# A change to a kernel

A Trainium2 kernel in raw Bass. Each change is traced through the code before it is run; then its result is given, and at the end why.

## The inputs

From the reference program:

~~~python
D_MODEL = 1024
BATCH = 1
SEQ = 1024
DEPTH = 1
PLE_DIM = 256
RWKV_WIDTH = 512
RWKV_HEAD = 64
RWKV_HEADS = RWKV_WIDTH // RWKV_HEAD
DECAY_LORA = 64
AAA_LORA = 64
GATE_LORA = 128
GMLP_WIDTH = D_MODEL - RWKV_WIDTH
GMLP_HEADS = 8
GMLP_HEAD = GMLP_WIDTH // GMLP_HEADS
CHUNK = 128
D_FF = 2816
RMS_EPS = 1e-6
LN_EPS = 1e-5
GN_EPS = 64e-5
RWKV_COLS = 3 * RWKV_WIDTH + DECAY_LORA + AAA_LORA + GATE_LORA
IN_COLS = RWKV_COLS + 2 * GMLP_WIDTH
RWKV_SPLITS = (RWKV_WIDTH, 2 * RWKV_WIDTH, 3 * RWKV_WIDTH,
               3 * RWKV_WIDTH + DECAY_LORA, 3 * RWKV_WIDTH + DECAY_LORA + AAA_LORA)
kernel_name = 'hybrid_rwkv7_chunked_gmlp_macaron_ple'
~~~

The reference program's inputs, by name, type and shape:

~~~text
x: float32 [1, 1024, 1024]
p: float32 [1, 1, 1024, 256]
norm_ffn1: float32 [1, 1024]
ffn1_w1: float32 [1, 1024, 2816]
ffn1_w3: float32 [1, 1024, 2816]
ffn1_w2: float32 [1, 2816, 1024]
norm_mix: float32 [1, 1024]
w_in: float32 [1, 1024, 2816]
shift_mu: float32 [1, 1792]
rwkv_w0: float32 [1, 512]
rwkv_w_decay: float32 [1, 64, 512]
rwkv_a0: float32 [1, 512]
rwkv_w_aaa: float32 [1, 64, 512]
rwkv_w_gate: float32 [1, 128, 512]
rwkv_k_k: float32 [1, 512]
rwkv_k_a: float32 [1, 512]
rwkv_r_k: float32 [1, 8, 64]
rwkv_gn_g: float32 [1, 512]
rwkv_gn_b: float32 [1, 512]
sgu_ln_g: float32 [1, 512]
sgu_ln_b: float32 [1, 512]
sgu_w_s: float32 [1, 8, 128, 128]
sgu_b_s: float32 [1, 8, 128]
w_out: float32 [1, 1024, 1024]
norm_ffn2: float32 [1, 1024]
ffn2_w1: float32 [1, 1024, 2816]
ffn2_w3: float32 [1, 1024, 2816]
ffn2_w2: float32 [1, 2816, 1024]
norm_ple: float32 [1, 1024]
w_ple_gate: float32 [1, 1024, 1024]
w_ple: float32 [1, 256, 1024]
norm_final: float32 [1024]
~~~

## The kernel

This version passes the check below. Parts that the changes do not touch are left out, as marked.

~~~python
from contextlib import ExitStack
import numpy as np
import concourse.bass as bass
from concourse import mybir
F32 = mybir.dt.float32
F32R = mybir.dt.float32r
U32 = mybir.dt.uint32
ALU = mybir.AluOpType
ACT = mybir.ActivationFunctionType
AX_X = mybir.AxisListType.X
P = 128
NB = 512
# ... lines 13 to 19 left out
        self.name, self.iters, self.body, self.first = name, iters, body, first_unit
# ... lines 21 to 30 left out
def build(nc, io, out):
    x, p = io["x"], io["p"]
    T, D = x.shape[1], x.shape[2]
    F = io["ffn1_w1"].shape[2]
    KD = D // P
    HALVES = T // NB
# ... lines 37 to 40 left out
    IN_COLS = io["w_in"].shape[2]
    assert D == UNIT and HALVES == 2 and FT % 2 == 0 and IN_COLS % (2 * P) == 0
    stages, unit = {}, 0
    for name, iters, body, ring, start, raw_ring, width in (
        ("ffn1", FT // 2, 6, SPLIT_SLOTS, 0, RAW_SLOTS, UNIT),
        ("w_in", IN_COLS // P // 2, 2, 2, 0, 2, UNIT),
        ("w_out", KD // 2, 2, 2, 0, 2, UNIT),
        ("ffn2", FT // 2, 6, SPLIT_SLOTS, 2, RAW_SLOTS, UNIT),
# ... lines 49 to 59 left out
    ZT = IN_COLS // P
# ... lines 61 to 63 left out
    with ExitStack() as ctx:
# ... lines 65 to 70 left out
        hT = sb("hT", [P, KD, T])
# ... lines 72 to 83 left out
        NORMS = ("ffn1", "mix", "ffn2", "ple", "final")
# ... lines 85 to 98 left out
        sq = sb("sq", [P, 4, NB])
# ... lines 100 to 105 left out
        with ExitStack() as ffn_phase:
# ... lines 107 to 109 left out
            hid = sb("hid", [P, 2, NB], F32, ffn_phase)
# ... lines 111 to 117 left out
        assert HALVES * NB == T
# ... lines 119 to 215 left out
        raw_ready = {n: [sem(f"raw_ready_{n}{i}") for i in range(s.raw_ring)] for n, s in stages.items()}
        high_done = sem("high_done")
        w_split = sem("w_split")
        w_free = sem("w_free")
        const_ready = sem("const_ready")
        made = sem("made")
        x_ready = [sem(f"x_ready{i}") for i in range(TT // 2)]
        x_turned = sem("x_turned")
        vecs_turned = sem("vecs_turned")
        vecs_ready = sem("vecs_ready")
        x_used_act = sem("x_used_act")
        x_used_dve = sem("x_used_dve")
        tiles = HALVES * KD
        SUMMED_BY_POOL = ("ffn1", "mix", "ple")
        NORM_PER = dict(squared=tiles, summed=tiles, spread=HALVES, rooted=HALVES, inverted=HALVES,
                        high=tiles, ready=tiles)
        norm = {k: sem(f"norm_{k}") for k in NORM_PER}
# ... lines 233 to 239 stand in the diff
        ffn = {}
        for n in ("ffn1", "ffn2"):
            ffn[n] = {k: sem(f"{n}_{k}") for k in
                      ("up", "scaled", "silued", "banks_free", "product", "high", "hid_ready", "down", "added")}
        pT = {k: sem(f"p_{k}") for k in ("loaded", "turned", "high", "ready")}
        gate = {k: sem(f"gate_{k}") for k in ("done", "scaled", "sigmoid", "product", "added")}
        gain_ready = sem("gain_ready")
        fin = {k: sem(f"result_{k}") for k in ("turned", "copied", "stored0", "stored1", "stored2", "stored3")}
        def items(last):
            return [(0, 0), (1, 0), (0, 1), (1, 1)] if last else [(0, 0), (0, 1), (1, 0), (1, 1)]
        def frees(m, last):
            return (1 if m >= 2 else 0) if last else m % 2
        if True:
            win = {k: sem(f"w_in_{k}") for k in ("done", "copied")}
            z_stored = [sem("z_stored0"), sem("z_stored1")]
            mix_consts = sem("mix_consts")
            mix_made = sem("mix_made")
            ws_turned = sem("ws_turned")
            ws_placed = sem("ws_placed")
            y_high = sem("y_high")
# ... lines 260 to 264 left out
            z_scratch = nc.dram_tensor("z_scratch", (ZT * P, T + 1), F32, kind="Internal").ap()
            PER = dict(
# ... lines 267 to 270 left out
                v_norm=1, v_affine=2, mixed=1, mixed_b=1, sgu=1,
# ... lines 272 to 280 left out
        io_w = {"ffn1": ("ffn1_w1", "ffn1_w3", "ffn1_w2"), "ffn2": ("ffn2_w1", "ffn2_w3", "ffn2_w2")}
# ... lines 282 to 290 left out
        def _(sp):
# ... lines 292 to 300 left out
            def load_u_and_v(c):
                sp.dma_start(gc[:], z_scratch[SHIFTED * P:ZT * P, bass.ds(c * C + 1, C)]
                             .rearrange("(k p) c -> p k c", p=P)).then_inc(ev["g_loaded"], 16)
            def load_chunk(c):
# ... lines 305 to 307 left out
                if isinstance(c, int):
                    for j in range(2):
                        sp.wait_ge(z_stored[j], 16 * (1 + ZT // 2))
                sp.wait_ge(ev["sgu"], at("sgu", c - 1))
                load_u_and_v(c)
            for s in stages.values():
                if s.name == "w_out":
                    for j in range(2):
                        sp.wait_ge(z_stored[j], 16 * (1 + SHIFTED // 2))
# ... lines 317 to 319 left out
                with sp.Fori(0, s.iters) as i:
                    for j in range(s.body):
                        u = i * s.body + (s.first + j)
                        sp.wait_ge(w_split, u + (1 + RAW_SLOTS - s.raw_ring))
                        slot = s.raw_at(j)
                        dst = raw[:, slot:slot + UNIT]
# ... lines 326 to 330 left out
                        if s.name == "gate":
                            sp.dma_start(
                                raw[:, slot + UNIT:slot + s.unit].rearrange("p (k c) -> p k c", c=P),
# ... lines 334 to 337 left out
                sp.wait_ge(fin[f"stored{t}"], 16 * (TT // 4))
        @block.gpsimd
        def _(pool):
            pool.sem_inc(w_split, RAW_SLOTS)
            pool.memset(ident[:], 0.0).then_inc(made, 1)
            pool.memset(ones[:], 1.0).then_inc(made, 1)
            pool.memset(inv_width[:], 1.0 / D).then_inc(made, 1)
            pool.memset(zero[:], 0.0).then_inc(made, 1)
            pool.memset(neg_half[:], -0.5).then_inc(made, 1)
            pool.memset(rms_eps[:], 1e-6).then_inc(made, 1)
            pool.wait_ge(made, 6)
            pool.affine_select(out=ident[:], in_=ident[:], compare_op=ALU.not_equal, fill=1.0,
                               base=0, pattern=[[-1, P]], channel_multiplier=1).then_inc(made, 1)
            if True:
                for k, n in PER.items():
                    pool.sem_inc(ev[k], 2 * n)
            NORM_OF = {"ffn1": "ffn1", "w_in": "mix", "gate": "ple"}
            def norm_part(name):
# ... lines 356 to 361 stand in the diff
                        else:
                            pool.wait_ge(norm["summed"], in_norm(name, "summed", n))
                            pool.tensor_tensor(sums[:, h, :], sums[:, h, :], sq[:, n % 4, :],
                                               ALU.add).then_inc(norm["summed"], 1)
            def mix_constants():
                pool.wait_ge(ffn["ffn1"]["added"], 4 + stages["ffn1"].iters * 2 * KD)
                pool.memset(zout[:, :, 0:1], 0.0).then_inc(mix_made, 1)
                pool.wait_ge(mix_consts, 16 * MIX_CONSTS)
                rk = VECTORS["rwkv_r_k"]
                pool.tensor_tensor(rk_heads[:], vecs[:, rk:rk + KR].unsqueeze(2).to_broadcast([P, KR, 2]),
                                   head_cols.unsqueeze(1).to_broadcast([P, KR, 2]),
                                   ALU.mult).then_inc(mix_made, 1)
                ka = VECTORS["rwkv_k_a"]
                pool.tensor_tensor(ka_rest[:], ones[:].to_broadcast([P, KR]), vecs[:, ka:ka + KR],
                                   ALU.subtract).then_inc(mix_made, 1)
            def shift(c, tiles, k):
                n = tiles.stop - tiles.start
                mu0 = VECTORS["shift_mu"]
                mu = vecs[:, mu0 + tiles.start:mu0 + tiles.stop].unsqueeze(2).to_broadcast([P, n, C])
                pool.tensor_tensor(zs[:, tiles, :], zc[:, tiles, 0:C], zc[:, tiles, 1:C + 1],
                                   ALU.subtract).then_inc(ev["shifted"], 1)
                pool.wait_ge(ev["shifted"], at("shifted", c, k + 1))
                pool.tensor_tensor(zs[:, tiles, :], zs[:, tiles, :], mu, ALU.mult).then_inc(ev["shifted"], 1)
                pool.wait_ge(ev["shifted"], at("shifted", c, k + 2))
                pool.tensor_tensor(zs[:, tiles, :], zs[:, tiles, :], zc[:, tiles, 1:C + 1],
                                   ALU.add).then_inc(ev["shifted"], 1)
            def wide(name, k=KR):
                v = VECTORS[name]
                return vecs[:, v:v + k].unsqueeze(2).to_broadcast([P, k, C])
            def pool_lora(c):
                pool.wait_ge(ev["z_loaded"], at("z_loaded", c))
                pool.wait_ge(ev["a_raw"], at("a_raw", c - 1))
                shift(c, slice(LORA, SHIFTED), 0)
            def pool_v_rs(c):
                pool.wait_ge(ev["v_ve"], at("v_ve", c))
                pool.tensor_tensor(v_rs[:], v_mv[:, 1:2], neg_half[:], ALU.pow).then_inc(ev["v_rs"], 1)
            def pool_front(c, first=False):
                pool.wait_ge(ev["nat_turned"], at("nat_turned", c - 1))
                pool.wait_ge(ev["pr_ready"], at("pr_ready", c - 1))
                pool.wait_ge(ev["k_ready"], at("k_ready", c - 1))
                shift(c, slice(0, LORA), 3)
# ... lines 403 to 410 stand in the diff
                pool.tensor_tensor(kkT[:], kz, wide("rwkv_k_k"), ALU.mult).then_inc(ev["kk_raw"], 1)
                pool.wait_ge(ev["kk_raw"], at("kk_raw", c, 1))
                pool.tensor_tensor(tmpT[:], kkT[:], kkT[:], ALU.mult).then_inc(ev["kk_raw"], 1)
                if not first:
                    pool_v_rs(c)
# ... lines 416 to 421 stand in the diff
                pool.tensor_tensor(kpT[:], kpT[:], ka_rest[:].unsqueeze(2).to_broadcast([P, KR, C]),
                                   ALU.add).then_inc(ev["kp"], 1)
                pool.wait_ge(ev["kp"], at("kp", c, 2))
                pool.tensor_tensor(kpT[:], kpT[:], kz, ALU.mult).then_inc(ev["kp"], 1)
# ... lines 426 to 433 stand in the diff
                pool.tensor_tensor(vn[:], vn[:], ln_b[:], ALU.add).then_inc(ev["v_affine"], 1)
            def head_wide(x):
                return x.unsqueeze(2).to_broadcast([P, G, HD])
            def heads(x):
                return x.rearrange("p (h d) -> p h d", d=HD)
            def pool_tail(c, par):
                pool.wait_ge(ev["var"], at("var", c))
                pool.tensor_tensor(var[:], var[:], neg_half[:].to_broadcast([P, G]), ALU.pow).then_inc(ev["y_rs"], 1)
                pool.wait_ge(ev["y_rs"], at("y_rs", c))
                pool.tensor_tensor(heads(yc[:]), heads(yc[:]), head_wide(var[:]), ALU.mult).then_inc(ev["y_fin"], 1)
                for k, (op, other) in enumerate(((ALU.mult, gn_g), (ALU.add, gn_b), (ALU.add, bv),
                                                 (ALU.mult, g_nat[par]))):
                    pool.wait_ge(ev["y_fin"], at("y_fin", c, k + 1))
                    pool.tensor_tensor(yc[:], yc[:], other[:], op).then_inc(ev["y_fin"], 1)
            def pool_rest(c, par, first, last):
                if not last:
                    pool_lora(c + 1)
# ... lines 451 to 507 left out
        def _(pe):
            pe.sem_inc(w_free, SPLIT_SLOTS)
# ... lines 510 to 513 left out
            def half(h):
                return slice(h * NB, (h + 1) * NB)
            def turn_vecs():
                pe.wait_ge(const_ready, 16 * len(VECTORS))
                pe.transpose(psum[:, 0, 0:n_rows], vec_rows[:], ident[0:n_rows, 0:n_rows]).then_inc(vecs_turned, 1)
            def turn_x(h):
                for t in range(h * (TT // 2), (h + 1) * (TT // 2)):
                    if t % 2 == 0:
                        pe.wait_ge(x_ready[t // 2], 16)
                    for q in range(2):
                        if t >= 2:
                            pe.wait_ge(x_used_dve if q == 0 else x_used_act, t - 1)
                        for k in range(4):
                            m = pe.transpose(psum[:, 4 + 2 * (t % 2) + q, k * P:(k + 1) * P],
                                             xs[:, t, (4 * q + k) * P:(4 * q + k + 1) * P], ident[:])
                        m.then_inc(x_turned, 1)
            def spread_sums(name, h):
                if name == "ffn1" and h == 0:
                    pe.wait_ge(x_used_dve, TT)
                    pe.wait_ge(x_used_act, TT)
                if name in ("mix", "ple"):
                    s = ffn["ffn1" if name == "mix" else "ffn2"]
# ... lines 536 to 541 stand in the diff
                          start=True, stop=True).then_inc(norm["spread"], 1)
            def ready(name, h, k):
                pe.wait_ge(norm["ready"], in_norm(name, "ready", h * KD + k + 1))
            def ffn_products(name, st):
                s = ffn[name]
                pe.sem_inc(s["banks_free"], 2)
                pe.sem_inc(s["added"], 4)
                def group(i, first):
                    for f in range(2):
                        for h in range(HALVES):
                            for w in range(2):
                                u = 2 * f + w
                                if h == 0:
                                    pe.wait_ge(w_split, i * 6 + (st.first + u + 1 + RAW_SLOTS))
                                bank = 2 * h + w
                                if w == 0:
                                    pe.wait_ge(s["banks_free"], i * 4 + (2 * f + h + 1))
                                for k in range(KD):
                                    if first and f == 0 and w == 0:
                                        ready(name, h, k)
                                    m = products(psum[:, bank, :], st.split_at(u) + k * P,
                                                 aH[:, k, half(h)], aL[:, k, half(h)],
# ... lines 564 to 576 stand in the diff
                        pe.wait_ge(s["hid_ready"], i * 4 + (3 + h))
                        for d in range(KD):
                            bank = 4 + (h * KD + d) % 4
                            pe.wait_ge(s["added"], i * (2 * KD) + (h * KD + d + 1))
                            for f in range(2):
                                m = products(psum[:, bank, :], st.split_at(4 + f) + d * P,
                                             hidH[:, f, half(h)], hidL[:, f, half(h)],
                                             f == 0, f == 1)
                            m.then_inc(s["down"], 1)
                group(0, True)
                with pe.Fori(1, st.iters) as i:
                    group(i, False)
            def turn_p():
                pe.wait_ge(pT["loaded"], 16)
                for t in range(TT):
                    if t >= 2:
                        pe.wait_ge(pT["ready"], t - 1)
                    for k in range(KP):
# ... lines 595 to 597 left out
            def gate_products(st):
                pe.sem_inc(gate["added"], 2)
                def group(i, first, last):
                    for m, (j, h) in enumerate(items(last)):
# ... lines 602 to 604 left out
                        for k in range(KD):
                            if first and j == 0:
                                ready("ple", h, k)
                            products(psum[:, 2 * (m % 2), :], w + k * P, aH[:, k, half(h)],
                                     aL[:, k, half(h)], k == 0, k == KD - 1)
                        for k in range(KP):
                            mm_ = products(psum[:, 2 * (m % 2) + 1, :], w + UNIT + k * P,
                                           pTH[:, k, half(h)], pTL[:, k, half(h)],
                                           k == 0, k == KP - 1)
                        mm_.then_inc(gate["done"], 1)
                        if first and j == 0:
                            spread_sums("ple", h)
# ... lines 617 to 622 left out
            def result_sums(h):
                pe.wait_ge(tile_summed, in_tiles("final", tiles - (2 if h == 0 else 0)))
# ... lines 625 to 627 left out
                m.then_inc(norm["spread"], 1)
            def turn_result():
                pe.wait_ge(norm["rooted"], in_norm("final", "rooted", 1))
                for t in range(TT):
                    if t == TT // 2:
                        result_sums(1)
                    for q in range(2):
# ... lines 635 to 637 left out
                        for k in range(4):
                            m = pe.transpose(psum[:, bank, k * P:(k + 1) * P],
                                             hT[:, 4 * q + k, t * P:(t + 1) * P], ident[:])
                        m.then_inc(fin["turned"], 1)
            def w_in_products(st):
                pe.sem_inc(win["copied"], 4)
                def group(i, first):
                    for j in range(2):
                        pe.wait_ge(w_split, i * 2 + (st.first + j + 1 + RAW_SLOTS))
                        for h in range(HALVES):
                            n = 2 * j + h
                            pe.wait_ge(win["copied"], i * 4 + (n + 1))
                            for k in range(KD):
                                if first and j == 0:
                                    ready("mix", h, k)
                                m = products(psum[:, n, :], st.split_at(j) + k * P, aH[:, k, half(h)],
                                             aL[:, k, half(h)], k == 0, k == KD - 1)
                            m.then_inc(win["done"], 1)
                            if first and j == 0:
                                spread_sums("mix", h)
# ... lines 658 to 662 left out
            def w_out_products(st):
                pe.sem_inc(w_out_added, 4)
                def group(i, first, last):
                    for n, (j, h) in enumerate(items(first or last)):
                        pe.wait_ge(w_split, i * 2 + (st.first + j + 1 + RAW_SLOTS))
                        pe.wait_ge(w_out_added, i * 4 + (n + 1))
                        for k in range(KD):
                            if first and j == 0:
                                pe.wait_ge(y_split, h * KD + k + 1)
                            m = products(psum[:, n, :], st.split_at(j) + k * P, aH[:, k, half(h)],
                                         aL[:, k, half(h)], k == 0, k == KD - 1)
# ... lines 674 to 691 left out
            def head_at(slot):
                return 2 * (slot % 4) + slot // 4
# ... lines 694 to 697 left out
            def pe_front(piece, c, par, rwkv=True, sgu=True):
                if piece == 0 and rwkv:
# ... lines 700 to 710 left out
                if piece == 1 and rwkv:
# ... lines 712 to 717 left out
                if piece == 1 and sgu:
                    pe.wait_ge(ev["gelu"], at("gelu", c))
                    pe.wait_ge(ev["sgu"], at("sgu", c - 1))
# ... lines 721 to 724 left out
                if piece == 2 and rwkv:
# ... lines 726 to 730 left out
                if piece == 3 and rwkv:
# ... lines 732 to 736 left out
                if piece == 4 and sgu:
# ... lines 738 to 741 left out
                if piece == 5 and rwkv:
# ... lines 743 to 757 left out
            def pe_rest(c, par, first, last):
# ... lines 759 to 797 left out
                for slot in range(G):
                    h = head_at(slot)
                    mm(psum[:, 6 + h % 2, cols(h // 2)], pr[rows(h), h // 2, 0, :], state[rows(h), h // 2, :],
                       slot % 4 == 0, False)
                for slot in range(G):
                    h = head_at(slot)
                    m = mm(psum[:, 6 + h % 2, cols(h // 2)], mq[:, slot, 0, :], v_nat[:, cols(h)],
                           False, slot % 4 == 3)
                m.then_inc(ev["gmk"], 1)
                for lev in range(LEVELS):
# ... lines 808 to 821 left out
                    if not last:
                        pe_front(lev, c + 1, 1 - par)
# ... lines 824 to 836 left out
                for slot in range(G):
                    h = head_at(slot)
                    m = mm(psum[:, h % 2, cols(h // 2)], xq[:, slot, 0, :], gv[:, cols(h)])
# ... lines 840 to 847 left out
                for slot in range(G):
                    h = head_at(slot)
                    m = mm(psum[:, 4 + h % 2, cols(h // 2)], xq[:, slot, 1, :], u_nat[:, cols(h)],
                           False, slot % 4 == 3)
                m.then_inc(ev["y_raw"], 1)
            def turn_b_and_k(c):
                pe.wait_ge(ev["b_ready"], at("b_ready", c))
                pe.wait_ge(ev["k_ready"], at("k_ready", c))
                for bank, src in ((2, bT), (3, kT)):
                    for k in range(KR):
                        m = pe.transpose(psum[:, bank, k * P:(k + 1) * P], src[:, k, :], ident[:])
                    m.then_inc(ev["nat_turned"], 1)
            def pe_outputs_start(pr):
                for slot in range(G):
                    h = head_at(slot)
                    mm(psum[:, 4 + h % 2, cols(h // 2)], pr[rows(h), h // 2, 1, :], state[rows(h), h // 2, :],
                       slot % 4 == 0, False)
                for slot in range(G):
                    h = head_at(slot)
                    mm(psum[:, 4 + h % 2, cols(h // 2)], mq[:, slot, 1, :], v_nat[:, cols(h)], False, False)
                for h in range(G):
                    mm(psum[rows(h), 7, (h // 2) * HD:(h // 2 + 1) * HD], k_nat[:, cols(h)], v_nat[:, cols(h)],
                       h < 2, False)
# ... lines 871 to 880 stand in the diff
                    for b in range(2):
                        pe_rest(i * 2 + (1 + b), 1 - b, False, False)
                pe_rest(CHUNKS - 1, 1, False, True)
            pe.wait_ge(made, 7)
            turn_x(0)
            turn_vecs()
            ffn_products("ffn1", stages["ffn1"])
            w_in_products(stages["w_in"])
            pe_mix()
            w_out_products(stages["w_out"])
            ffn_products("ffn2", stages["ffn2"])
            gate_products(stages["gate"])
            turn_result()
        @block.scalar
        def _(act):
            def half(h):
                return slice(h * NB, (h + 1) * NB)
            def load_x():
# ... lines 899 to 912 left out
            def place_x(h):
                for t in range(h * (TT // 2), (h + 1) * (TT // 2)):
                    act.wait_ge(x_turned, 2 * t + 2)
                    act.activation(hT[:, 4:8, t * P:(t + 1) * P],
                                   psum[:, 4 + 2 * (t % 2) + 1, :].rearrange("p (k c) -> p k c", c=P),
                                   ACT.Copy).then_inc(x_used_act, 1)
            def high(name, gain, h, k):
                act.activation(aH[:, k, half(h)], hT[:, k, half(h)], ACT.Copy,
                               scale=vecs[:, gain + k:gain + k + 1]).then_inc(norm["high"], 1)
            def square(name, h, k):
                n = h * KD + k
                if n >= 4:
                    act.wait_ge(norm["summed"], in_norm(name, "summed", n - 3))
                act.activation(sq[:, n % 4, :], hT[:, k, half(h)], ACT.Square).then_inc(norm["squared"], 1)
            def highs(name, gain, h, final, squares=True):
                for k in range(KD):
                    final(h, k)
                    high(name, gain, h, k)
                    if squares:
                        square(name, h, k)
            def root(name, h):
                act.wait_ge(norm["spread"], in_norm(name, "spread", h + 1))
                act.activation(rs[:, h, :], psum[:, 4 + h, :], ACT.Sqrt, bias=rms_eps[:]).then_inc(norm["rooted"], 1)
            def hidden(name, st):
                s = ffn[name]
                def group(i, first):
                    for f in range(2):
                        for h in range(HALVES):
# ... lines 941 to 946 left out
                            act.activation(hidH[:, f, half(h)], hid[:, h, :], ACT.Copy).then_inc(s["high"], 1)
# ... lines 948 to 959 left out
            def gate_sigmoid(st):
                act.wait_ge(ffn["ffn2"]["added"], 4 + st_ffn2.iters * 2 * KD)
# ... lines 962 to 973 left out
            def load_mix_consts():
                act.wait_ge(ffn["ffn1"]["added"], 4 + stages["ffn1"].iters * 2 * KD)
# ... lines 976 to 989 left out
            def store_z(st):
                for j in range(2):
                    act.sem_inc(z_stored[j], 16)
                act.wait_ge(mix_made, 1)
                with act.Fori(0, st.iters) as i:
                    for j in range(2):
                        act.wait_ge(z_stored[j], i * 16 + 16)
                        act.sem_inc(zout_free, 1)
                        act.wait_ge(win["copied"], i * 4 + (4 + 2 * j + 2))
                        act.dma_start(z_scratch[bass.ds(i * 2 * P + j * P, P), :],
                                      zout[:, j, :]).then_inc(z_stored[j], 16)
# ... lines 1001 to 1007 left out
            def act_front(piece, c, par):
                if piece == 0:
# ... lines 1010 to 1019 left out
                if piece == 1:
# ... lines 1021 to 1023 left out
                if piece == 2:
# ... lines 1025 to 1030 left out
                    def tiles(x):
                        return x.rearrange("p (b k) c -> p b k c", k=2)
                    act.activation(tiles(e_in[:]), incl, ACT.Exp).then_inc(ev["exps"], 1)
                    act.activation(tiles(e_ex[:]), excl, ACT.Exp).then_inc(ev["exps"], 1)
                    act.activation(tiles(e_neg[:]), incl, ACT.Exp, scale=-1.0).then_inc(ev["exps"], 1)
# ... lines 1036 to 1092 left out
            def act_mix():
                act_inputs(0)
                for piece in range(6):
                    act_front(piece, 0, 0)
                    if piece == 1:
# ... lines 1098 to 1102 left out
                act_rest(CHUNKS - 1, 1, False, True)
                act.wait_ge(ev["y_placed"], at("y_placed", CHUNKS - 2))
                act.wait_ge(ev["sgu"], at("sgu", CHUNKS - 1))
                act.wait_ge(ev["y_raw"], at("y_raw", CHUNKS - 1))
                for h in range(HALVES):
                    if h == 1:
                        act_place_y(CHUNKS - 1)
                        act.wait_ge(ev["y_placed"], at("y_placed", CHUNKS - 1))
                    for k in range(KD):
                        act.activation(aH[:, k, half(h)], y_out[:, k, half(h)], ACT.Copy).then_inc(y_high, 1)
            load_x()
            act.wait_ge(made, 7)
            g = VECTORS["norm_ffn1"]
            for h in range(HALVES):
                place_x(h)
                if h == 0:
                    act.wait_ge(vecs_ready, 1)
                act.wait_ge(x_used_dve, (h + 1) * (TT // 2))
# ... lines 1121 to 1129 stand in the diff
            load_mix_consts()
            for h in range(HALVES):
                root("mix", h)
            store_z(stages["w_in"])
            act_mix()
            act.dma_start(p_rows[:], p[0, 0].rearrange("(t q) c -> q t c", q=P)).then_inc(pT["loaded"], 16)
            split_p()
            n = 4 * (stages["w_out"].iters - 1) + 4
            for h in range(HALVES):
                highs("ffn2", VECTORS["norm_ffn2"], h,
                      lambda h, k: k == 0 and act.wait_ge(w_out_added, n + 2 * h + 2), squares=False)
            hidden("ffn2", stages["ffn2"])
            st_ffn2 = stages["ffn2"]
            for h in range(HALVES):
                highs("ple", VECTORS["norm_ple"], h, after_adds("ffn2", st_ffn2))
            gate_sigmoid(stages["gate"])
            for h in range(HALVES):
                act.wait_ge(norm["spread"], in_norm("final", "spread", h + 1))
                c = h * (TT // 2)
                act.activation(rstd[:, c:c + TT // 2], psum[:, 4 if h == 0 else 0, 0:TT // 2], ACT.Sqrt,
                               bias=rms_eps[:]).then_inc(norm["rooted"], 1)
            for t in range(1, TT, 2):
                store_result(act, t)
        @block.vector
        def _(dve):
            def half(h):
                return slice(h * NB, (h + 1) * NB)
            def place_x(h):
                for t in range(h * (TT // 2), (h + 1) * (TT // 2)):
                    dve.wait_ge(x_turned, 2 * t + 1)
                    dve.tensor_copy(hT[:, 0:4, t * P:(t + 1) * P],
                                    psum[:, 4 + 2 * (t % 2), :].rearrange("p (k c) -> p k c", c=P)
                                    ).then_inc(x_used_dve, 1)
            def low(name, h, k):
                gain = VECTORS["norm_" + name] + k
                dve.wait_ge(norm["high"], in_norm(name, "high", h * KD + k + 1))
# ... lines 1166 to 1172 stand in the diff
                    return
                dve.tensor_tensor(sq[:, slot, :], hk, hk, ALU.mult).then_inc(tile_squared, 1)
                dve.wait_ge(tile_squared, n + in_tiles(name, 0))
                dve.wait_ge(tile_summed, n + in_tiles(name, -1))
                dve.tensor_tensor(sums[:, h, :], sums[:, h, :], sq[:, slot, :], ALU.add).then_inc(tile_summed, 1)
            def invert(name, h):
                dve.wait_ge(norm["rooted"], in_norm(name, "rooted", h + 1))
                dve.reciprocal(rs[:, h, :], rs[:, h, :]).then_inc(norm["inverted"], 1)
                dve.wait_ge(norm["inverted"], in_norm(name, "inverted", h + 1))
            def hidden_and_adds(name, st, next_norm):
                s = ffn[name]
                def group(i, first, last):
                    for f in range(2):
                        for h in range(HALVES):
                            n = 2 * f + h
                            dve.wait_ge(s["up"], i * 4 + (n + 1))
                            if first and f == 0:
                                invert(name, h)
                            dve.tensor_tensor(silu[:, h, :], psum[:, 2 * h, :], rs[:, h, :],
                                              ALU.mult).then_inc(s["scaled"], 1)
                            if h == 1:
                                dve.sem_inc(w_free, 2)
                            dve.tensor_tensor(hid[:, h, :], psum[:, 2 * h + 1, :], rs[:, h, :],
# ... lines 1196 to 1198 left out
                            dve.tensor_tensor(hid[:, h, :], silu[:, h, :], hid[:, h, :],
                                              ALU.mult).then_inc(s["product"], 1)
                            dve.wait_ge(s["high"], i * 4 + (n + 1))
                            dve.tensor_tensor(hidL[:, f, half(h)], hid[:, h, :],
                                              hidH[:, f, half(h)].bitcast(F32),
                                              ALU.subtract).then_inc(s["hid_ready"], 1)
                    for h in range(HALVES):
                        for d in range(KD):
                            n = h * KD + d
                            dve.wait_ge(s["down"], i * (2 * KD) + (n + 1))
                            if n == 2 * KD - 1:
                                dve.sem_inc(w_free, 2)
                            dve.wait_ge(s["added"], i * (2 * KD) + (n + 1))
                            dve.scalar_tensor_tensor(out=hT[:, d, half(h)], in0=psum[:, 4 + n % 4, :],
                                                     scalar=0.5, in1=hT[:, d, half(h)],
# ... lines 1214 to 1222 left out
            def scale_z(st):
                def group(i, first):
                    for j in range(2):
                        dve.wait_ge(zout_free, i * 2 + (j + 1))
                        for h in range(HALVES):
                            n = 2 * j + h
                            dve.wait_ge(win["done"], i * 4 + (n + 1))
                            if h == 1:
                                dve.sem_inc(w_free, 1)
# ... lines 1232 to 1246 left out
            def gate_adds(st):
                def group(i, first, last):
                    for m, (j, h) in enumerate(items(last)):
                        s = silu[:, m % 2, :]
                        dve.wait_ge(gate["done"], i * 4 + (m + 1))
                        if frees(m, last):
                            dve.sem_inc(w_free, frees(m, last))
# ... lines 1254 to 1260 left out
                        hk = hT[:, bass.ds(i * 2 + j, 1), half(h)].rearrange("p a c -> p (a c)")
                        dve.tensor_tensor(hk, hk, s, ALU.add).then_inc(gate["added"], 1)
                        dve.wait_ge(gate["added"], i * 4 + (m + 3))
                        sum_square("final", i * 4 + (m + 1), hk, m, h, first and j == 0)
# ... lines 1265 to 1268 left out
            def scale_result():
                dve.wait_ge(gain_ready, 16)
                for t in range(TT):
                    if t % (TT // 2) == 0:
                        n = 1 + t // (TT // 2)
                        dve.wait_ge(norm["rooted"], in_norm("final", "rooted", n))
                        dve.reciprocal(rstd[:, t:t + TT // 2], rstd[:, t:t + TT // 2]).then_inc(norm["inverted"], 1)
                        dve.wait_ge(norm["inverted"], in_norm("final", "inverted", n))
# ... lines 1277 to 1291 left out
            def dve_front(piece, c, par, rwkv=True, sgu=True):
                kz, rz = zs[:, KR:2 * KR, :], zs[:, 0:KR, :]
                bank7 = psum[:, 7, :].rearrange("p (k c) -> p k c", c=P)
                if piece == 0 and rwkv:
# ... lines 1296 to 1298 left out
                if piece == 1 and sgu:
# ... lines 1300 to 1306 left out
                if piece == 2 and rwkv:
                    dve.wait_ge(ev["kk_sums"], at("kk_sums", c))
                    dve.tensor_scalar(kk_rn[:], psum[:, 6, 0:G], 1e-24, None, ALU.max).then_inc(ev["kk_clamped"], 1)
                if piece == 2 and sgu:
# ... lines 1311 to 1313 left out
                if piece == 3 and rwkv:
# ... lines 1315 to 1322 left out
                if piece == 4 and rwkv:
# ... lines 1324 to 1329 left out
                if piece == 4 and sgu:
# ... lines 1331 to 1333 left out
                    dve.tensor_tensor(y_out[:, KR:2 * KR, bass.ds(c * C, C)], mixed[:], gc[:, 0:KR, :],
                                      ALU.mult).then_inc(ev["sgu"], 1)
                if piece == 5 and rwkv:
                    dve.wait_ge(ev["bonus_raw"], at("bonus_raw", c))
                    dve.tensor_copy(bonus[:, par, :], psum[:, 6, 0:G]).then_inc(ev["bonus"], 1)
            def dve_rest(c, par, first, last):
# ... lines 1340 to 1362 left out
                for lev in range(LEVELS):
                    for g in range(2):
                        n = 2 * lev + g
                        dve.wait_ge(ev["delta"], at("delta", c, n + 1))
                        dve.sem_inc(delta_seen, 1)
# ... lines 1368 to 1371 left out
                    if not last:
                        dve_front(lev, c + 1, 1 - par)
# ... lines 1374 to 1388 left out
                                  ALU.add).then_inc(ev["mean"], 1)
                dve.wait_ge(ev["mean"], at("mean", c, 1))
                dve.tensor_scalar(mean[:], mean[:], 1.0 / HD, None, ALU.mult).then_inc(ev["mean"], 1)
                dve.wait_ge(ev["mean"], at("mean", c))
                if not first:
                    dve.wait_ge(ev["y_turned"], at("y_turned", c - 1))
                for e in range(2):
                    m = dve.tensor_tensor(yc[:].rearrange("p (k e d) -> p e k d", e=2, d=HD)[:, e],
                                          psum[:, 4 + e, 0:NB // 2].rearrange("p (k d) -> p k d", d=HD),
                                          mean[:, e * KR:(e + 1) * KR].unsqueeze(2).to_broadcast([P, KR, HD]),
                                          ALU.subtract)
                m.then_inc(ev["yc"], 1)
                if last:
                    dve_variance(c)
            def dve_variance(c):
                dve.wait_ge(ev["ysq"], at("ysq", c))
                dve.tensor_reduce(var[:], ysq[:].rearrange("p (h d) -> p h d", d=HD), AX_X, ALU.add
                                  ).then_inc(ev["var"], 1)
# ... lines 1407 to 1416 stand in the diff
                    for b in range(2):
                        dve_rest(i * 2 + (1 + b), 1 - b, False, False)
                dve_rest(CHUNKS - 1, 1, False, True)
            def add_w_out(st):
                def y_low(h):
                    for k in range(KD):
                        dve.wait_ge(y_high, h * KD + k + 1)
                        dve.tensor_tensor(aL[:, k, half(h)], y_out[:, k, half(h)],
                                          aH[:, k, half(h)].bitcast(F32), ALU.subtract).then_inc(y_split, 1)
                def group(i, first, last):
                    for n, (j, h) in enumerate(items(first or last)):
                        dve.wait_ge(w_out_done, i * 4 + (n + 1))
                        if frees(n, first or last):
                            dve.sem_inc(w_free, frees(n, first or last))
                        hk = hT[:, bass.ds(i * 2 + j, 1), half(h)].rearrange("p a c -> p (a c)")
                        dve.tensor_tensor(hk, hk, psum[:, n, :], ALU.add).then_inc(w_out_added, 1)
                        dve.wait_ge(w_out_added, i * 4 + (n + 5))
                        sum_square("ffn2", i * 4 + (n + 1), hk, n, h, first and j == 0)
                        if first and n == 0:
                            y_low(1)
                        if last and n == 1:
                            for k in range(KD):
                                low("ffn2", 0, k)
                y_low(0)
                group(0, True, False)
                with dve.Fori(1, st.iters - 1) as i:
                    group(i, False, False)
                split_p()
                group(st.iters - 1, False, True)
                for k in range(KD):
                    low("ffn2", 1, k)
            for h in range(HALVES):
                place_x(h)
                if h == 0:
                    dve.wait_ge(vecs_turned, 1)
                    dve.tensor_copy(vecs[:], psum[:, 0, 0:n_rows]).then_inc(vecs_ready, 1)
                    dve.wait_ge(vecs_ready, 1)
# ... lines 1454 to 1459 stand in the diff
            add_w_out(stages["w_out"])
            hidden_and_adds("ffn2", stages["ffn2"], "ple")
            gate_adds(stages["gate"])
            scale_result()
_INS = ['x', 'p', 'norm_ffn1', 'ffn1_w1', 'ffn1_w3', 'ffn1_w2', 'norm_mix', 'w_in', 'shift_mu',
        'rwkv_w0', 'rwkv_w_decay', 'rwkv_a0', 'rwkv_w_aaa', 'rwkv_w_gate', 'rwkv_k_k', 'rwkv_k_a',
        'rwkv_r_k', 'rwkv_gn_g', 'rwkv_gn_b', 'sgu_ln_g', 'sgu_ln_b', 'sgu_w_s', 'sgu_b_s', 'w_out',
        'norm_ffn2', 'ffn2_w1', 'ffn2_w3', 'ffn2_w2', 'norm_ple', 'w_ple_gate', 'w_ple', 'norm_final']
def shape_constants(P=128, levels=6):
    row, col = np.arange(P)[:, None], np.arange(P)[None, :]
    mid = row <= P // 2 - 1
    unit = -np.exp(np.float32(-0.5))
    incl, excl = (row <= col), (row < col)
    pairs = (row // 2 == col // 2) & excl
    head = np.stack([np.arange(P) < P // 2, np.arange(P) >= P // 2], axis=1)
    parts = [unit * (incl.astype(np.float32) - mid), unit * (excl.astype(np.float32) - mid),
             row > col, pairs, incl, excl, incl, head]
# ... lines 1477 to 1495 left out
~~~

## The check

Each version is built for the chip and then run in the instruction-level simulator with its race detector on. The run must end, and the outputs must be finite and agree with the reference within bounds. A version can fail by a data race, a semaphore race, a deadlock, NaN or inf, wrong values, a read of memory that it has not written, or a refusal by the build. The simulator fills memory that was never written with NaN and refuses most reads of bytes that still belong to an earlier tile.

## Change 1, to the kernel above

~~~diff
--- before.py
+++ after.py
@@ -233,7 +233,7 @@
         tile_squared = sem("tile_squared")
         tile_summed = sem("tile_summed")
         def in_tiles(name, count):
-            return ("ffn2", "final").index(name) * tiles + count
+            return {"ffn1": 0, "ffn2": KD, "final": KD + tiles}[name] + count
         def in_norm(name, k, count):
             order = SUMMED_BY_POOL if k in ("squared", "summed") else NORMS
             return order.index(name) * NORM_PER[k] + count
@@ -356,6 +356,9 @@
                 for h in range(HALVES):
                     for k in range(KD):
                         n = h * KD + k
+                        if name == "ffn1" and h == 1:
+                            pool.sem_inc(norm["summed"], 1)
+                            continue
                         pool.wait_ge(norm["squared"], in_norm(name, "squared", n + 1))
                         if k == 0:
                             pool.tensor_copy(sums[:, h, :], sq[:, n % 4, :]).then_inc(norm["summed"], 1)
@@ -403,8 +406,6 @@
                 pool.wait_ge(ev["shifted"], at("shifted", c))
                 if first:
                     pool.wait_ge(win["copied"], 4 + 2 * ZT)
-                    for j in range(2):
-                        pool.wait_ge(z_stored[j], 16 * (1 + ZT // 2))
                 pool.wait_ge(ev["kk_unit"], at("kk_unit", c - 1))
                 pool.wait_ge(ev["b_ready"], at("b_ready", c - 1))
                 kz, rz = zs[:, KR:2 * KR, :], zs[:, 0:KR, :]
@@ -416,6 +417,8 @@
                 pool.wait_ge(ev["kk_clamped"], at("kk_clamped", c))
                 pool.tensor_tensor(kk_rn[:], kk_rn[:], neg_half[:].to_broadcast([P, G]),
                                    ALU.pow).then_inc(ev["kk_rn"], 1)
+                if first:
+                    pool_v_rs(c)
                 pool.wait_ge(ev["a_ready"], at("a_ready", c))
                 pool.tensor_tensor(kpT[:], aT[:], wide("rwkv_k_a"), ALU.mult).then_inc(ev["kp"], 1)
                 pool.wait_ge(ev["kp"], at("kp", c, 1))
@@ -426,8 +429,6 @@
                 pool.wait_ge(ev["kp"], at("kp", c))
                 pool.wait_ge(ev["bonus_raw"], at("bonus_raw", c - 1))
                 pool.tensor_tensor(rkT[:], rz, kpT[:], ALU.mult).then_inc(ev["rk"], 1)
-                if first:
-                    pool_v_rs(c)
                 pool.wait_ge(ev["v_norm"], at("v_norm", c))
                 pool.tensor_tensor(vn[:], vn[:], ln_g[:], ALU.mult).then_inc(ev["v_affine"], 1)
                 pool.wait_ge(ev["v_affine"], at("v_affine", c, 1))
@@ -536,6 +537,8 @@
                     pe.wait_ge(s["added"], 4 + FT // 2 * 2 * KD)
                 if name == "ffn2":
                     pe.wait_ge(tile_summed, in_tiles(name, tiles))
+                elif name == "ffn1" and h == 1:
+                    pe.wait_ge(tile_summed, in_tiles(name, KD))
                 else:
                     pe.wait_ge(norm["summed"], in_norm(name, "summed", (h + 1) * KD))
                 pe.matmul(psum[:, 4 + h, :], inv_width[:].to_broadcast([P, P]), sums[:, h, :],
@@ -564,13 +567,15 @@
                                                  k == 0, k == KD - 1)
                                 if w == 1:
                                     m.then_inc(s["up"], 1)
-                                elif first and name == "ffn1" and f == 0 and h == 0:
-                                    turn_x(1)
+                                elif first and name == "ffn1" and f == 0:
+                                    if h == 0:
+                                        turn_x(1)
+                                    else:
+                                        spread_sums(name, 0)
                             if first and f == 0 and name != "ffn1":
                                 spread_sums(name, h)
                             if first and f == 0 and name == "ffn1" and h == 1:
-                                for half_ in range(HALVES):
-                                    spread_sums(name, half_)
+                                spread_sums(name, 1)
                     for f in range(2):
                         pe.wait_ge(w_split, i * 6 + (st.first + 4 + f + 1 + RAW_SLOTS))
                     for h in range(HALVES):
@@ -871,10 +876,8 @@
             def pe_mix():
                 pe.wait_ge(ws_placed, 2)
                 pe.wait_ge(mix_made, 3)
-                for piece in range(6):
-                    pe_front(piece, 0, 0, sgu=False)
-                for piece in range(6):
-                    pe_front(piece, 0, 0, rwkv=False)
+                for piece, rwkv in ((0, True), (1, True), (2, True), (1, False), (3, True), (5, True), (4, False)):
+                    pe_front(piece, 0, 0, rwkv, not rwkv)
                 pe.wait_ge(mix_made, 4)
                 pe_rest(0, 0, True, False)
                 with pe.Fori(0, CHUNKS // 2 - 1) as i:
@@ -1121,9 +1124,9 @@
                 act.wait_ge(x_used_act, (h + 1) * (TT // 2))
                 for k in range(KD):
                     high("ffn1", g, h, k)
-            for h in range(HALVES):
-                for k in range(KD):
-                    square("ffn1", h, k)
+            for k in range(KD):
+                square("ffn1", 0, k)
+            act.sem_inc(norm["squared"], KD)
             hidden("ffn1", stages["ffn1"])
             for h in range(HALVES):
                 highs("mix", VECTORS["norm_mix"], h, after_adds("ffn1", stages["ffn1"]))
@@ -1166,7 +1169,7 @@
                 dve.scalar_tensor_tensor(out=aL[:, k, half(h)], in0=hT[:, k, half(h)],
                                          scalar=vecs[:, gain:gain + 1], in1=aH[:, k, half(h)].bitcast(F32),
                                          op0=ALU.mult, op1=ALU.subtract).then_inc(norm["ready"], 1)
-            def sum_square(name, n, hk, slot, h, first):
+            def sum_square(name, n, hk, slot, h, first, sq=sq):
                 if first:
                     dve.sem_inc(tile_squared, 1)
                     dve.tensor_tensor(sums[:, h, :], hk, hk, ALU.mult).then_inc(tile_summed, 1)
@@ -1407,10 +1410,9 @@
                 dve.wait_ge(ev["var"], at("var", c, 1))
                 dve.tensor_scalar(var[:], var[:], 1.0 / HD, 64e-5, ALU.mult, ALU.add).then_inc(ev["var"], 1)
             def dve_mix():
-                for piece in range(6):
-                    dve_front(piece, 0, 0, sgu=False)
-                for piece in range(6):
-                    dve_front(piece, 0, 0, rwkv=False)
+                for piece, rwkv in ((0, True), (2, True), (1, False), (3, True), (2, False), (4, True), (5, True),
+                                    (4, False)):
+                    dve_front(piece, 0, 0, rwkv, not rwkv)
                 dve.wait_ge(mix_made, 4)
                 dve_rest(0, 0, True, False)
                 with dve.Fori(0, CHUNKS // 2 - 1) as i:
@@ -1454,6 +1456,8 @@
                 dve.wait_ge(x_used_act, (h + 1) * (TT // 2))
                 for k in range(KD):
                     low("ffn1", h, k)
+            for k in range(KD):
+                sum_square("ffn1", k + 1, hT[:, k, half(1)], k % 2, 1, k == 0, hid)
             hidden_and_adds("ffn1", stages["ffn1"], "mix")
             scale_z(stages["w_in"])
             dve_mix()
~~~

### Trace

1. The diff in order.
 - `in_tiles`: bases become ffn1 0, ffn2 KD, final KD+tiles, on `tile_squared` and `tile_summed`.
 - Pool `norm_part`: for ffn1 and h=1, the eight sums become eight `pool.sem_inc(norm["summed"], 1)`.
 - `pool_front`: the first chunk loses its `z_stored` waits, and `pool_v_rs` moves from after `rkT` to after `kk_rn`.
 - `spread_sums`: ffn1, h=1 waits on `tile_summed`.
 - `ffn_products`: `spread_sums(name, 0)` moves between the w=0 and w=1 products of h=1.
 - `pe_mix` and `dve_mix`: the first chunk's pieces are interleaved.
 - ScalarE: squares of ffn1 h=1 become `act.sem_inc(norm["squared"], KD)`.
 - `sum_square`: gains an `sq` argument. VectorE uses `hid` with it for ffn1 h=1.

2. Bases of `in_tiles`. KD = 1024/128 = 8, and tiles = 16. For ffn1, k=0 does `dve.sem_inc(tile_squared, 1)` and a product that brings `tile_summed` to 1. At k=1 the square brings squared to 2, the wait is 2+0, the summed wait is 2-1 = 1, and the add makes 2. At k=4 the waits are 5 and 4. At k=7 they are 8 and 7, and both end at 8. For ffn2 the base is 8, so n=3 waits for squared 11 (8 + two firsts + one). Final has base 24. `result_sums(0)` waits for 24+14 = 38, the old 30 plus the 8 new counts. The counts agree.

3. `hid` as scratch. Its shape is [P, 2, NB], and slot is k % 2. k=1 writes slot 1 and k=3 writes it again. Is k=1's add done by then? At k=2 VectorE waited for `tile_summed` >= 2, which that add supplies. The last read of slot 0 is k=6's add, confirmed by k=7's wait for 7. The last read of slot 1 is k=7's add. `hid[:, 1, :]` is next written after `invert(name, 1)`, which needs ScalarE's root and hence the spread that waits for `tile_summed` >= 8. Both slots are written before they are read, and all operands are F32 in SBUF. This closes.

4. `sums[:, 1, :]` in ffn1 now has VectorE as its sole writer, and TensorE waits `in_tiles("ffn1", 8)` = 8. The `hT` half it squares is placed under `x_used_act` and `x_used_dve`, and `low` reads it beforehand. No other writer remains, because Pool takes `continue`.

5. Moved spread. `turn_x(1)` is issued after f=0, h=0, w=0. `spread_sums("ffn1", 0)` follows h=1, w=0 and waits for `x_used_*` >= TT, so banks 4 to 7 are drained before bank 4 is written. Accumulation in bank 2 is already complete and lies in another bank. VectorE's path to `place_x(1)` needs `turn_x(1)`, which precedes this on the same queue, so no cycle appears. The second spread uses bank 5.

6. The replacement increments. ScalarE issues `square("ffn1", 0, 7)`, whose `.then_inc(norm["squared"], 1)` fires when the activation completes. The next line is `act.sem_inc(norm["squared"], KD)`, with no wait between. Can +8 arrive before that activation finishes? The Trainium skill's PSUM page states that a sequencer-only instruction, semaphore operations included, waits only for earlier instructions to be dispatched, and that its increment can fire while the engine instruction is in flight.
 Numbers: before square 7, ScalarE waits for `norm["summed"]` >= 4. Thus squares 0 to 3 are certainly complete, while 4 to 7 may be queued or running. Once `sem_inc` fires, `norm["squared"]` can read 12 to 15 with square 7 unfinished.
 Pool at n=7 does `pool.wait_ge(norm["squared"], in_norm(name, "squared", n + 1))`, that is >= 8. 7+8 = 15 meets it without square 7. Pool then reads `sq[:, 3, :]` while ScalarE is writing it. Pool's other wait, `norm["summed"]` >= 7, concerns its own additions only and does not cover square 7.

7. The Pool side has the same form. At n=7 the add `.then_inc(norm["summed"], 1)` is issued after a wait for 7. Then come eight `pool.sem_inc(norm["summed"], 1)` with no wait for the add. The first can bring the semaphore to 8 with the add in flight. TensorE's `spread_sums("ffn1", 0)` waits for `in_norm("ffn1", "summed", 8)` = 8 and then reads `sums[:, 0, :]`. Two different increments can meet that wait: the add's, or a bare one. The other wait before the matmul, `x_used_*`, does not involve Pool's add.

8. Do the kept bare increments have this form? `dve.sem_inc(tile_squared, 1)` in `sum_square` comes either before any engine increment of that semaphore or after VectorE has waited for its last engine increment. `pe.sem_inc(s["added"], 4)` and the `ev` credits precede the engine increments they accompany. In contrast, the two new ones follow an unfinished engine increment of the same semaphore. The totals are right afterwards: squared 16 and summed 16, so mix begins at base 16 as `in_norm` expects. The fault lies in order, not count.

9. First-chunk orders. TensorE runs rwkv pieces 0, 1, 2, 3, 5 and sgu pieces 1, 4. VectorE runs rwkv 0, 2, 3, 4, 5 and sgu 1, 2, 4. Each nonempty piece appears once. Pool gives `kk_rn`, then waits for `v_ve` before `a_ready`. VectorE gives `kk_clamped` in piece 2 before sgu piece 1, so `kk_rn` does not wait on sgu work. sgu piece 1 on TensorE waits for gelu, whose lines and the bank numbers are left out. No cycle is visible in the printed lines.

10. Removed `z_stored` waits. SP still waits for `16 * (1 + ZT // 2)` before `load_u_and_v` of a Python-integer chunk. Whether `kkT` or `tmpT` shares storage with `zout` depends on left-out allocations, so nothing is concluded there.

11. Weighing. The tile counts, `hid` reuse and bank moves hold. The firm finding is in ffn1's first sums: bare increments of `norm["squared"]` and `norm["summed"]` are unordered against the last engine increment, so waits at 8 can be met by the wrong one. It is met before the mix phase. The consequence includes an unordered data read, but the root is a wait that different increments can meet. The forecast is a semaphore race. The remaining doubt is whether the simulator treats a bare increment as ordered behind the same engine's work.

Verdict before the run: it fails with a semaphore race (chance of passing: 32 in 100).

### Result

The version failed with a semaphore race.

~~~text
SemaphoreRace: Activation (I-5662) increments semaphore 126:norm_squared from 8 to 16 and is not ordered after Pool (I-466)'s wait for it >= 5, which can be met by Activation (I-5655) (incremented it to 5) and also by this update: on hardware the wait may pass after either.
~~~

## Trying a fix

Step 6 found this: I-5662 is `act.sem_inc(norm["squared"], KD)`, 8 to 16; I-466 is Pool's n=4 wait, counted by `square("ffn1", 0, 4)`, I-5655. ScalarE must wait for 8 first. Step 7's Pool increments need the same wait on `norm["summed"]`.

~~~diff
--- before.py
+++ after.py
@@ -358,4 +358,5 @@
                         n = h * KD + k
                         if name == "ffn1" and h == 1:
+                            pool.wait_ge(norm["summed"], in_norm(name, "summed", n))
                             pool.sem_inc(norm["summed"], 1)
                             continue
@@ -1127,4 +1128,5 @@
             for k in range(KD):
                 square("ffn1", 0, k)
+            act.wait_ge(norm["squared"], in_norm("ffn1", "squared", KD))
             act.sem_inc(norm["squared"], KD)
             hidden("ffn1", stages["ffn1"])
~~~

ScalarE's +8 now follows all eight counted squares, so it is ordered after the increments behind Pool's waits for 5 to 8. Pool's first bare increment follows the last add, and each later wait is met by the increment before it. Totals stay 16 and 16, and no wait depends on later work, so no deadlock arises. The remaining risk is the first chunk's new piece order and dropped `z_stored` waits, whose banks and allocations are left out. Chance of passing: 77 in 100.

The patched version passed the check.

The run confirms that both waits together pass, though the patched version was not run on a chip. The patch cures the fault; the totals stay. The Pool hunk had no run of its own. Of its eight waits the first, for 8, orders the bare increments after the last add; the other seven only wait for Pool's own bare increment. Given up: ScalarE goes on past the last square, and Pool past the last add, only once it is complete.

## Why change 1 failed

For a wait for at least a count, an uncounted increment that could stand in for a counted one is safe only if it is ordered after the wait, or after the increments that the wait counted. The message reports neither order for the +8. ScalarE's last wait before it, for `norm["summed"]` >= 4, orders it after Pool's wait for 4 but not after the wait for 5.

Before the change each printed increment of `norm["squared"]` and `norm["summed"]` belonged to a square, a copy or an add, so no bare increment could stand in for unfinished work.

A chip can be harmed. The Trainium skill's PSUM page says that a sequencer-only semaphore operation may fire while an earlier engine instruction is in flight. With four squares complete, 4+8 = 12 would release Pool's wait for 5 onto an unfinished `sq[:, 0, :]`.

The trace in hindsight. The forecast was right, decided by step 6. It worked the wait for 8, while the message names the wait for 5; the same +8 meets both.

Step 2 is false at "n=3 waits for squared 11 (8 + two firsts + one)": the call passes `i * 4 + (n + 1)` = 4, so the wait is 8+4 = 12, after two firsts and two squares.

Step 11's doubt is settled: the update came after all eight squares, and the checker still objected. Step 7's second fault, Pool's bare increments, was not reported; the patched version orders them. Steps 9 and 10 rested partly on left-out lines; the patched version keeps the new piece order and the dropped `z_stored` waits, and it passed.

To carry over. For a bare `sem_inc`, such as one that replaces dropped work to keep a semaphore's totals, check every wait on that semaphore that it could meet in place of a counted increment, on any engine, not only the last: the increment must be ordered after each such wait, or after the increments which that wait counted.
